# A change to a kernel

A Trainium2 kernel in Tile. Each change is traced through the code before it is run; then its result is given, and at the end why.

## The inputs

From the reference program:

~~~python
D_MODEL = 1024
BATCH = 1
SEQ = 1024
DEPTH = 1
PLE_DIM = 256
MLA_HEADS = 8
QK_NOPE = 64
QK_ROPE = 32
V_HEAD = 64
Q_LORA = 384
KV_LORA = 256
ROPE_THETA = 10000.0
Q_BLOCK = 128
SSM_WIDTH = 512
SSM_GROUP = 16
SSM_GROUPS = SSM_WIDTH // SSM_GROUP
SSM_STATE = 64
DT_MIN = 1e-3
DT_MAX = 1e-1
D_FF = 2816
LN_EPS = 1e-5
RMS_EPS = 1e-6
ALPHA = (2.0 * DEPTH) ** 0.25
BETA = (8.0 * DEPTH) ** -0.25
MLA_WIDTH = MLA_HEADS * V_HEAD
SPLIT_POINTS = (Q_LORA,
                Q_LORA + KV_LORA,
                Q_LORA + KV_LORA + QK_ROPE,
                Q_LORA + KV_LORA + QK_ROPE + SSM_WIDTH,
                Q_LORA + KV_LORA + QK_ROPE + SSM_WIDTH + D_MODEL)
IN_COLS = Q_LORA + KV_LORA + QK_ROPE + SSM_WIDTH + 2 * D_MODEL
_first_inputs = first_inputs
_narrow_inputs = first_inputs
CTX_LEN = 256
GRID_W = 64
N_MIXERS = 4
BRANCH_W = D_MODEL // 2
MIX_W = N_MIXERS * BRANCH_W
HEAD_DIM = 64
N_HEADS_A = BRANCH_W // HEAD_DIM
A_CONV = 4
RG_C = 8.0
B_CONV = 3
def setup_inputs(seed=0):
    out = dict(first_inputs(seed))
    for name, value in second_inputs(seed + 1).items():
        if name != "x":
            out[name + "_2"] = value
    return out
def setup_inputs(seed=0):
    import zlib
    import numpy as np
    out = dict(_drawn_inputs(seed))
    spreads = {}
    factors = {'ctx_2': 64.0,
     'c_ctx_2': 64.0,
     'mod_b_2': 8.0,
     'norm_g_2': 8.0,
     'a_wr_2': 64.0,
     'a_br_2': 64.0,
     'a_wi_2': 52.696,
     'a_bi_2': 64.0,
     'a_lam_2': 40.088,
     'b_conv_2': 3.737,
     'c_conv_2': 25.252,
     'c_ln_g_2': 200.0,
     'c_ln_b_2': 200.0,
     'c_pw_2': 7.765,
     'c_pw_b_2': 200.0,
     'd_w_2': 4.682,
     'd_b_2': 200.0,
     'd_scale_2': 31.169,
     'a_conv_2': 8.0}
    for name, (base, spread) in spreads.items():
        noise = np.random.default_rng([zlib.crc32(name.encode()), seed]).standard_normal(out[name].shape)
        drawn = base * np.exp(spread * noise) if base else spread * noise
        out[name] = __import__('jax').numpy.asarray(drawn.astype(out[name].dtype))
    for name, factor in factors.items():
        out[name] = (out[name] * factor).astype(out[name].dtype)
    return out
~~~

## The kernel

This version passes the check below. Parts that the changes do not touch are left out, as marked.

~~~python
from contextlib import ExitStack
import numpy as np
import concourse.bass as bass
import concourse.tile as tile
from concourse import mybir
F32 = mybir.dt.float32
F32R = mybir.dt.float32r
I32 = mybir.dt.int32
AF = mybir.ActivationFunctionType
ALU = mybir.AluOpType
AX = mybir.AxisListType
PSUM = bass.MemoryType.PSUM
DRAM = bass.MemoryType.DRAM
P = 128
S = 1024
D = 1024
# ... lines 17 to 20 left out
ALPHA = 2.0 ** 0.25
LN_EPS = 1e-5
RMS_EPS = 1e-6
class Net:
    def __init__(self, tc, I, ctx):
        self.tc, self.nc, self.I, self.ctx = tc, tc.nc, I, ctx
        nc = self.nc
        self.const = ctx.enter_context(tc.tile_pool(name="const", bufs=1))
        self.stream = ctx.enter_context(tc.tile_pool(name="stream", bufs=1))
        self.ps = ctx.enter_context(tc.tile_pool(name="ps", bufs=1, space=PSUM))
        self.dram = ctx.enter_context(tc.tile_pool(name="dram", bufs=1, space=DRAM))
# ... lines 32 to 37 left out
    def uid(self, s):
        self.n += 1
        return f"{s}_{self.n}"
# ... lines 41 to 44 left out
    def pool(self, name, side=None):
        return self.tc.tile_pool(name=self.uid(name), bufs=1, side=side, reuse_waits="tile")
# ... lines 47 to 52 left out
    def raw(self, src, shape, part=None):
        t = self.stream.tile(shape, F32, tag="raw", bufs=3, name=self.uid("raw"))
# ... lines 55 to 85 left out
        for _ in range(3):
# ... lines 87 to 97 left out
    def norm_rows(self, xs, q, eps=LN_EPS):
# ... lines 99 to 121 left out
    def bcast_row(self, pool, row, scale, tag, t=None):
        n = row.shape[-1]
        if t is None:
            t = pool.tile([P, n], F32, tag=tag, name=self.uid(tag))
        self.nc.sync.dma_start(t, row.to_broadcast([P, n]))
        if scale != 1.0:
            self.nc.scalar.mul(t, t, scale)
        return t
# ... lines 130 to 156 left out
    def second_half(self, tiles, xc, f0, pool, g=None, b=None):
        v = self.nc.vector
        def piece(k):
            fs = []
            for i in range(2):
                fs.append(pool.tile([P, HALF], F32, tag="F", bufs=3, name=self.uid("F")))
                self.feature_tile(tiles, k + 4 * i, fs[i], g, b, False)
            f1, f2 = fs
            put = lambda i, x: self.split(x, hi=xc[i][0][:, k], lo=xc[i][1][:, k])
            put(2, f2)
            d = f0[:, k]
            v.tensor_tensor(out=d, in0=d, in1=f1, op=ALU.subtract)
            put(3, d)
            v.tensor_tensor(out=f1, in0=f1, in1=f2, op=ALU.subtract)
            put(5, f1)
            v.tensor_tensor(out=d, in0=d, in1=f2, op=ALU.add)
            put(4, d)
            z = f0[:, k + 4]
            v.tensor_tensor(out=z, in0=d, in1=z, op=ALU.subtract)
            put(6, z)
# ... lines 177 to 179 left out
    def up_lead(self, eq, wa, xc):
        nc, v = self.nc, self.nc.vector
        q = []
        for j in range(2):
            a = self.dn()
            self.mm12(a, wa[j], range(4), xc[0], True, True)
            q.append(self.half_tile(eq, "q", 4))
            nc.scalar.copy(q[j], a)
        s = self.half_tile(eq, "s11", 2)
        for j in range(2):
            a = self.dn()
            self.mm12(a, wa[j], range(4, 8), xc[1], True, True)
            o = self.half_tile(self.stream, "raw", 3) if j else s
# ... lines 193 to 198 left out
    def up_half(self, j, w, p, xc, eq, ep, s, lead):
        nc, v = self.nc, self.nc.vector
        L, U = slice(0, 4), slice(4, 8)
        cols = lambda f: w[:, f * P:(f + 1) * P].rearrange("(k p) m -> p k m", p=P)
        r0 = self.raw(cols(2 * p), [P, KD, P])
        wa = None if lead else self.split(r0)
        r1 = self.raw(cols(2 * p + 1), [P, KD, P])
        S = ep.tile([P, KD, P], F32, tag="S", bufs=2, name=self.uid("S"))
# ... lines 207 to 235 left out
        be = self.up()
        b, e = be[:, :HALF], be[:, HALF:]
# ... lines 238 to 254 left out
    def ffn_up(self, w1, w3, xc, eq, ep, hd, leads, tick):
        nc, v = self.nc, self.nc.vector
        hf, hs = hd
        for p in range(NF // 2):
            s = {}
            lead = leads[p] if p < len(leads) else None
# ... lines 261 to 271 stand in the diff
            v.tensor_tensor(out=g1, in0=s[0, 1], in1=s[1, 1], op=ALU.subtract)
            put(1, g1)
            v.tensor_tensor(out=g2, in0=g1, in1=s[0, 0], op=ALU.subtract)
            put2(0, g2)
            v.tensor_tensor(out=s[0, 1], in0=s[0, 0], in1=s[0, 1], op=ALU.subtract)
            put2(1, s[0, 1])
            put(2, s[1, 0])
            v.tensor_tensor(out=g2, in0=g2, in1=s[1, 0], op=ALU.add)
            put(3, g2)
            tick()
    def ffn_spill(self):
        if not hasattr(self, "hd"):
# ... lines 284 to 290 stand in the diff
        units = [(i, min(2, NP - i)) for i in range(0, NP, 2)]
        wv = w2.rearrange("(q j p) m -> j p q m", j=2, p=P)
        rp = vr.enter_context(self.pool("vr", side="right"))
        V = {}
        for k in ((0, 0), (1, 1), (0, 1)):
            V[k] = rp.tile([P, NP, HALF], F32, name=self.uid("V"))
# ... lines 297 to 301 left out
        def product(i, k, out, add=None, also=None):
            for u, (p0, n) in enumerate(units):
# ... lines 304 to 308 left out
                z = fp.tile([P, 2, 2, HALF], F32R, tag="v", bufs=2, name=self.uid("v"))
                self.split(V[k][:, ps], hi=z[:, 0, :n], lo=z[:, 1, :n])
                if i < 4:
                    h = self.split(self.raw(hf[i, :, ps], [P, n, HALF]))
                else:
                    h = [self.stream.tile([P, n, HALF], F32R, tag=tg, bufs=3, name=self.uid("h")) for tg in ("wh", "wl")]
                    for e in range(2):
                        nc.sync.dma_start(h[e].bitcast(F32), hs[i - 4, :, u, e, :n])
                for kk in range(n):
                    for t in range(4):
                        tk = slice(t * P, (t + 1) * P)
# ... lines 320 to 325 stand in the diff
        def odd():
            return [self.dn(), self.dn(), self.tr(), self.tr()]
        lo, hi = slice(0, HALF), slice(HALF, D)
        def ends(h):
            for t in range(h * 4, h * 4 + 4):
                x = self.stream.tile([P, D], F32, tag="raw", bufs=3, name=self.uid("res"))
                load(t, x)
                v.scalar_tensor_tensor(out=acc[t], in0=x, scalar=scale, in1=acc[t], op0=ALU.mult, op1=ALU.add)
            half(h)
# ... lines 335 to 337 left out
        V[1, 0] = fp.tile([P, NP, HALF], F32, name=self.uid("V"))
# ... lines 339 to 367 left out
        vr.close()
# ... lines 369 to 374 left out
G = 32
C16 = 16
T8 = 8
NCH = S // T8
GB = 4
PI2 = 2.0 * np.pi
class S5(Net):
# ... lines 382 to 408 left out
    def exact_exp(self, o, x, t):
# ... lines 410 to 412 left out
        self.round_to(n, r, 1.0 / np.log(2.0))
# ... lines 414 to 420 left out
    def exact_sincos(self, sn, cs, th, t):
        v = self.nc.vector
        m, r2, w, o = t
        self.round_to(m, th, 2.0 / np.pi)
        c1 = 1.5703125
        c2 = float((np.float32(np.pi / 2 - c1).view(np.int32) & np.int32(~0xFFF)).view(np.float32))
        self.reduce_by(th, m, (c1, c2, np.pi / 2 - c1 - c2))
# ... lines 428 to 437 left out
        for d, x, y in ((sn, w, o), (cs, o, w)):
            v.tensor_tensor(out=d, in0=y, in1=x, op=ALU.subtract)
            v.tensor_tensor(out=d, in0=d, in1=th, op=ALU.mult)
            v.tensor_tensor(out=d, in0=d, in1=x, op=ALU.add)
        v.tensor_scalar(out=r2, in0=r2, scalar1=4.0, scalar2=None, op0=ALU.is_equal)
        for d, one in ((sn, -1.0), (cs, 1.0)):
# ... lines 444 to 460 stand in the diff
        for i, nm in enumerate(("lam_re", "lam_im")):
            for d, s in enumerate("fb"):
                nc.sync.dma_start(rows[:, i, d * 64:(d + 1) * 64], I[f"ssm_{nm}_{s}"][0])
        for d, s in enumerate("fb"):
            nc.sync.dma_start(ldt[d * 64:(d + 1) * 64, :], I[f"ssm_log_dt_{s}"].to_broadcast([64, G]))
        nc.sync.dma_start(dT, I["ssm_d"][0].rearrange("g c -> c g"))
        yield "pe"
        pt = self.tr()
        for i in range(2):
            nc.tensor.transpose(pt[:, i * G:(i + 1) * G], rows[:, i, :], self.ident[:G, :G])
        v.tensor_copy(lam, pt[:, :2 * G].rearrange("p (a g) -> p a g", a=2))
        t = [w[:, i] for i in range(10)]
        dt, er = t[0], t[1]
        self.exact_exp(dt, ldt, t[2:5])
        yield
        v.tensor_tensor(out=t[5], in0=lam[:, 0], in1=dt, op=ALU.mult)
        self.exact_exp(er, t[5], t[2:5])
        yield
# ... lines 479 to 482 left out
        yield
# ... lines 484 to 487 left out
        for m in (1, 2, 4):
            top = [pw[:, i, m:m + 1].to_broadcast([P, m, G]) for i in range(2)]
            self.cmul([pw[:, i, m + 1:2 * m + 1] for i in range(2)], [pw[:, i, 1:m + 1] for i in range(2)], top,
                      [sc[:, i, :m] for i in range(2)])
        yield
        r8 = self.s5_r8
        v.tensor_tensor(out=r8, in0=er, in1=er, op=ALU.mult)
        for _ in range(2):
# ... lines 496 to 501 left out
        yield
# ... lines 503 to 510 left out
        self.cmul([be[:, 0], be[:, 1]], (t[2], pw[:, 1, 1]), (t[8], t[9]), [t[0], t[5]])
        v.tensor_scalar(out=t[8], in0=u[1], scalar1=-1.0, scalar2=None, op0=ALU.mult)
        self.cmul([f[:, 0], f[:, 1]], [pw[:, 0, 1], pw[:, 1, 1]], [u[0], t[8]], [t[0], t[5]])
        yield
        for i in range(2):
            asc = pw[:, i, 0:8, :]
            v.tensor_copy(po[0:64, i], asc[0:64])
            v.tensor_copy(po[64:128, i], asc[64:128, ::-1])
        v.tensor_scalar(out=u[1][0:64], in0=u[1][0:64], scalar1=-1.0, scalar2=None, op0=ALU.mult)
        for tab in (Bt, A):
# ... lines 521 to 524 left out
        for tab, lim in ((Bt, 16), (A, 8)):
            m = 1
            while m < lim:
                cb = [z.unsqueeze(1).to_broadcast([P, m, G]) for z in cur]
# ... lines 529 to 534 left out
                k += 1
                yield
        for tab, m in ((Bt, 16), (A, 8)):
            for i in range(2):
                v.tensor_tensor(out=nn[:, i, :m], in0=tab[:, i], in1=tab[:, i], op=ALU.mult)
            v.tensor_tensor(out=nn[:, 0, :m], in0=nn[:, 0, :m], in1=nn[:, 1, :m], op=ALU.add)
            v.tensor_scalar(out=nn[:, 0, :m], in0=nn[:, 0, :m], scalar1=-0.5, scalar2=1.5, op0=ALU.mult, op1=ALU.add)
# ... lines 542 to 558 stand in the diff
                    nc.sync.dma_start(B[d * 64:(d + 1) * 64, i], I[f"ssm_b_{nm}_{s}"][0, gs].rearrange("g p c -> p g c"))
                    nc.sync.dma_start(crow[:, i, d * 64:(d + 1) * 64], I[f"ssm_c_{nm}_{s}"][0, gs].rearrange("g c p -> (g c) p"))
            yield "pe"
            pt = self.tr()
            for i in range(2):
                nc.tensor.transpose(pt[:, i * 64:(i + 1) * 64], crow[:, i, :], self.ident[:64, :64])
            nc.scalar.copy(C.rearrange("p a g c -> p (a g c)"), pt[:, :2 * 64])
            bc = lambda z: [z[:, i, gs].unsqueeze(2).to_broadcast([P, GB, C16]) for i in range(2)]
            pair = lambda z: [z[:, 0], z[:, 1]]
            self.cmul(pair(bb), bc(be), pair(B), s2)
            self.cmul(pair(Br), bc(f), pair(bb), s2)
            yield
            def powers(tab, coef, o):
                pw = [tab[:, i, :, gs].rearrange("p t g -> p g t").unsqueeze(3).to_broadcast([P, GB, T8, C16])
                      for i in range(2)]
                cf = [coef[:, i].unsqueeze(2).to_broadcast([P, GB, T8, C16]) for i in range(2)]
                return self.cmul_parts([v4(z) for z in o], pw, cf, [v4(z) for z in s4])
            for g, what in zip(powers(po[:, :, ::-1], Br, R[:2]), (None, "pe")):
                g()
                yield what
            for i in range(2):
                pt = self.tr()
                for g in range(GB):
                    nc.tensor.transpose(pt[:, g * P:(g + 1) * P], R[i][:, g * P:(g + 1) * P], self.ident)
                z = R[2 if i == 0 else 0]
                nc.scalar.copy(z, pt)
                nc.sync.dma_start(sd[b, :, i, :], z)
                yield
            wre, wim = R[1], R[2]
            for g in powers(po, C, (wre, wim)):
                g()
                yield
            nc.scalar.mul(wim, wim, -1.0)
# ... lines 592 to 599 stand in the diff
            pk = self.tr()
            for g in range(GB):
                c = slice(g * P, (g + 1) * P)
                nc.tensor.matmul(pk[:64, c], lhsT=bd[0][:, g, :], rhs=wre[:, c], start=True, stop=False)
                nc.tensor.matmul(pk[:64, c], lhsT=bd[1][:, g, :], rhs=wim[:, c], start=False, stop=True)
            kr = R[0][:64].rearrange("p (g x) -> p g x", g=GB)
            nc.scalar.copy(R[0][:64], pk[:64])
            v.tensor_tensor(out=dg, in0=self.ident[:C16, :C16].unsqueeze(1).to_broadcast([C16, GB, C16]),
                            in1=dT[:, gs].unsqueeze(2).to_broadcast([C16, GB, C16]), op=ALU.mult)
            v.tensor_copy(kb0, kr[32:48, :, P - C16:P])
            v.tensor_tensor(out=kr[0:16, :, 0:C16], in0=kr[0:16, :, 0:C16], in1=dg, op=ALU.add)
            v.tensor_tensor(out=kr[0:16, :, 0:C16], in0=kr[0:16, :, 0:C16], in1=kb0, op=ALU.add)
            M = sd[b, :, 6, :].rearrange("p (g x) -> p g x", g=GB)
            for t in range(T8):
                rw = slice(t * C16, (t + 1) * C16)
                nc.sync.dma_start(M[rw, :, t * C16:], kr[0:C16, :, :P - t * C16])
                if t:
                    nc.sync.dma_start(M[rw, :, :t * C16], kr[32:32 + C16, :, (7 - t) * C16:7 * C16])
            yield
            ta = [A[:, i, :, gs].rearrange("p a g -> p g a").unsqueeze(3).to_broadcast([P, GB, 8, 16]) for i in range(2)]
            tb = [Bt[:, i, :, gs].rearrange("p b g -> p g b").unsqueeze(2).to_broadcast([P, GB, 8, 16]) for i in range(2)]
            for g in self.cmul_parts([vk(z) for z in R[1:]], ta, tb, [vk(z) for z in s4]):
                g()
                yield
            for i in range(2):
                nc.sync.dma_start(sd[b, :, 4 + i, :], R[1 + i])
            yield
    def s5_load(self, b, pool, sd, ud):
        tab = pool.tile([P, 7, GB * NCH], F32, tag="s5b_tab", bufs=2, name=self.uid("s5b_tab"))
        self.nc.sync.dma_start(tab, sd[b])
        U = pool.tile([P, GB, NCH], F32, tag="s5b_U", bufs=2, name=self.uid("s5b_U"))
        for t in range(T8):
            self.nc.sync.dma_start(U[t * C16:(t + 1) * C16],
                                   ud[b * GB * C16:(b + 1) * GB * C16, t, :].rearrange("(g c) k -> c g k", c=C16))
        return tab, U
    def s5_batch(self, b, pool, tab, U, zd):
        nc, v = self.nc, self.nc.vector
        g0 = b * GB
        gs = slice(g0, g0 + GB)
        N = GB * NCH
        L = NCH + 2
        def tl(shape, tag, bufs=1, dt=F32):
            return pool.tile(shape, dt, tag="s5b_" + tag, bufs=bufs, name=self.uid("s5b_" + tag))
        wiT, wre, wim, T, M = [tab[:, 0], tab[:, 1]], tab[:, 2], tab[:, 3], [tab[:, 4], tab[:, 5]], tab[:, 6]
        s4 = [tl([P, N], "t0"), tl([P, N], "t1")]
        pv = self.up()
        V = [pv[:, :HALF], pv[:, HALF:]]
        for i in range(2):
            for g in range(GB):
                c = slice(g * P, (g + 1) * P)
                nc.tensor.matmul(V[i][:, c], lhsT=wiT[i][:, c], rhs=U[:, g, :], start=True, stop=True)
        R = [tl([P, GB, L], "R0"), tl([P, GB, L], "R1")]
        dec = tl([P, GB, L], "dec", 2)
        nc.scalar.copy(dec, self.s5_r8[:, gs].unsqueeze(2).to_broadcast([P, GB, L]))
        v.memset(dec[0:64, :, 0:1], 0.0)
        v.memset(dec[64:128, :, L - 1:L], 0.0)
        k3 = lambda z: z.rearrange("p (g k) -> p g k", g=GB)
        for i in range(2):
            v.memset(R[i][:, :, 0:1], 0.0)
            v.memset(R[i][:, :, L - 1:L], 0.0)
        self.cmul([R[i][:, :, 1:L - 1] for i in range(2)], [k3(V[0]), k3(V[1])], [k3(z) for z in T],
                  [k3(z) for z in s4])
        flat = lambda z: z.rearrange("p g k -> p (g k)")
        n = GB * L
        Sp = []
        for i in range(2):
            o = tl([P, n + 2], f"O{i}")
            v.tensor_tensor_scan(out=o[0:64, 2:n + 2], data0=flat(dec)[0:64], data1=flat(R[i])[0:64],
                                 initial=0.0, op0=ALU.mult, op1=ALU.add)
            v.tensor_tensor_scan(out=o[64:128, 0:n][:, ::-1], data0=flat(dec)[64:128][:, ::-1],
                                 data1=flat(R[i])[64:128][:, ::-1], initial=0.0, op0=ALU.mult, op1=ALU.add)
            Sp.append(o)
        sp = [o[:, 2:n + 2].rearrange("p (g k) -> p g k", g=GB)[:, :, :NCH] for o in Sp]
        X = [tl([P, N], "w0"), tl([P, N], "w1")]
        T3, x3, t3 = [k3(z) for z in T], [k3(z) for z in X], [k3(z) for z in s4]
# ... lines 675 to 678 left out
        py = self.dn()
        for g in range(GB):
            c = slice(g * P, (g + 1) * P)
            nc.tensor.matmul(py[:, c], lhsT=M[:, c], rhs=U[:, g, :], start=True, stop=False)
            nc.tensor.matmul(py[:, c], lhsT=wre[:, c], rhs=X[0][:, c], start=False, stop=False)
            nc.tensor.matmul(py[:, c], lhsT=wim[:, c], rhs=X[1][:, c], start=False, stop=True)
        z = tl([P, GB, NCH], "z")
        nc.scalar.activation(out=z.rearrange("p g k -> p (g k)"), in_=py, func=AF.Gelu_apprx_tanh)
        for t in range(T8):
            nc.sync.dma_start(zd[g0 * C16:(g0 + GB) * C16, t, :].rearrange("(g c) k -> c g k", c=C16),
                              z[t * C16:(t + 1) * C16])
H = 8
SCALE = 96.0 ** -0.5
class Mid(S5):
    def load_vecs(self, names):
        nc, I = self.nc, self.I
        chunks, cur = [], []
        for nm in names:
            n = int(np.prod(I[nm].shape)) // P
            if sum(c[1] for c in cur) + n > P:
                chunks.append(cur)
                cur = []
            cur.append((nm, n))
        chunks.append(cur)
        V = self.const.tile([P, len(chunks), P], F32, name="vecs")
        self.vec = {}
        for i, ch in enumerate(chunks):
            r = self.stream.tile([P, P], F32, tag="raw", bufs=3, name=self.uid("vrow"))
            o = 0
            for nm, n in ch:
                a = I[nm]
                if len(a.shape) > 1:
                    dims = " ".join("abcdef"[:len(a.shape)])
                    a = a.rearrange(f"{dims} -> ({dims})")
                nc.sync.dma_start(r[o:o + n, :], a.rearrange("(n p) -> n p", p=P))
                self.vec[nm] = V[:, i, o:o + n]
# ... lines 715 to 727 left out
    def mm_cols2(self, w, c0, K, xh, xl):
# ... lines 729 to 733 left out
        for h in range(2):
            self.pump(999 if h else 4)
            p = self.up()
            for j in range(2):
                self.mm3(p[:, j * HALF:(j + 1) * HALF],
                         [((a[j][0][:, k], a[j][1][:, k]), (xh(k, h), xl(k, h))) for k in range(K)])
                if self.beside:
                    self.beside()
# ... lines 742 to 748 stand in the diff
                               p[:, j * HALF:(j + 1) * HALF].rearrange("p (k t) -> p t k", t=T8))
        for j in range(2):
            nc.sync.dma_start(ud[(i + j) * P:(i + j + 1) * P], ts[j])
    def latents(self, xT, apool, gpool):
        nc, w = self.nc, self.I["w_in"][0]
        xh = lambda k, h: xT[h][0][:, k]
        xl = lambda k, h: xT[h][1][:, k]
        lat = []
        for i in range(5):
# ... lines 758 to 760 left out
            lat.append(t)
        r = self.raw(w[:, 640:672].rearrange("(k p) m -> p k m", p=P), [P, KD, 32])
        n0 = self.split(r)
        wide = [self.stream.tile([P, KD, P], F32R, tag=tg, bufs=3, name=self.uid("kr")) for tg in ("wh", "wl")]
        for o, z in zip(wide, n0):
# ... lines 766 to 777 left out
    def gates(self, xT, gpool, gd, s5_step):
        nc, w = self.nc, self.I["w_in"][0]
        for i in range(16):
            p = self.mm_cols(w, 1184 + i * P, KD, lambda k, h: xT[h][0][:, k], lambda k, h: xT[h][1][:, k])
            t = gpool().tile([P, S], F32, tag="g", bufs=2, name=self.uid("g"))
            nc.scalar.activation(out=t, in_=p, func=AF.Tanh, scale=0.5)
# ... lines 784 to 791 left out
    def rms_latents(self, lat, tmp):
# ... lines 793 to 802 left out
        def scale(tmp):
# ... lines 804 to 820 left out
        return [lambda p, k=k: squares(k, p) for k in range(5)] + [scale] + \
            [lambda p, a=a, h=h: apply(*a, h, p) for a in ((0, (0, 1, 2), "q_norm_g"), (1, (3, 4), "kv_norm_g")) for h in range(2)]
    def attention(self, lat, kr, rpool, lpool, apool):
        nc, v, I = self.nc, self.nc.vector, self.I
        ckv = [self.split(z, pool=rpool, tag=("c1h", "c1l"), bufs=2) for z in lat[3:]]
        keys = [[rpool.tile([P, S], F32R, name=self.uid("k")) for _ in range(2)] for _ in range(2)]
        wt = dict(pool=lpool, tag=("awh", "awl"), bufs=2)
# ... lines 828 to 830 left out
        half = lambda c, h: c[:, h * HALF:(h + 1) * HALF]
        q_of, v_of, kb_of = {}, {}, {}
        def prep_k(j, h, st):
# ... lines 834 to 839 left out
            self.mm3(p, [((w[0][:, k], w[1][:, k]), (half(ckv[k][0], h), half(ckv[k][1], h))) for k in range(2)])
# ... lines 841 to 860 left out
        def prep_q(h, n, st):
            if n == 0:
                r = self.raw(wuq[:, h, :].rearrange("(k p) d -> p k d", p=P), [P, 3, 96])
                w = [lpool.tile([P, 3, P], F32R, tag=tg, bufs=2, name=self.uid("wq")) for tg in wt["tag"]] if h else \
                    [self.stream.tile([P, 3, P], F32R, tag=tg, bufs=3, name=self.uid("wq")) for tg in ("wh", "wl")]
# ... lines 866 to 879 left out
        def preps(h):
            j, a = divmod(h, 2)
            L = []
# ... lines 883 to 932 left out
        def values(m):
# ... lines 934 to 936 left out
            if qq == 0 and a == 0:
                outs.append(apool.tile([P, S], F32, tag="lat", bufs=6, name=self.uid("at")))
            po = self.dn()
# ... lines 940 to 981 left out
class Mix(Mid):
    def ssm_glu(self, zd, X, ypool, gpool):
        nc, v, I = self.nc, self.nc.vector, self.I
# ... lines 985 to 1009 left out
    def ssm_out(self, y, gd, ypool, gpool, gs0):
        nc, v, I = self.nc, self.nc.vector, self.I
        cut = lambda z: lambda k, h: z[:, k, h * HALF:(h + 1) * HALF]
        out = []
        for i in range(0, 8, 2):
            gs = gs0 if i == 0 else [self.gate_rows(gpool, gd, 8 + i + j) for j in range(2)]
            for j in range(2):
                out.append(ypool.tile([P, S], F32, tag="yb", bufs=8, name=self.uid("yb")))
# ... lines 1018 to 1025 left out
        nc, v, I = self.nc, self.nc.vector, self.I
# ... lines 1027 to 1040 left out
    def rows_times(self, xT, w, r0, K, evac, per=0, groups=None, flush=True):
        row = r0 if callable(r0) else lambda k: r0 + k * P
        groups = groups or [[(g * 4 + j, n) for j in range(4)] for g in range(2) for n in range(2)]
        for ig, group in enumerate(groups):
# ... lines 1045 to 1050 left out
            for k in range(K):
# ... lines 1052 to 1054 left out
                else:
                    if k % 2 == 0:
# ... lines 1057 to 1059 left out
                        else:
                            r = self.raw(w[o0:o0 + P, cs], [P, 2, HALF], 0)
                            self.nc.sync.dma_start(r[:, 1], w[o1:o1 + P, cs])
                        w2 = self.split(r)
                    wh, wl = w2[0][:, k % 2], w2[1][:, k % 2]
                self.pump(per)
                for (t, n), o in zip(group, out):
# ... lines 1067 to 1069 left out
                    for m, (a, b) in enumerate(((xh, wl), (xl, wh), (xh, wh))):
                        self.nc.tensor.matmul(o, lhsT=a, rhs=b[:, c], start=k == 0 and m == 0, stop=k == K - 1 and m == 2)
            for (t, n), o in zip(group, out):
                evac(t, n, o)
    def gb_rows(self, pool, g, b, scale):
        return (self.bcast_row(pool, self.I[g], scale, "bg"), self.bcast_row(pool, self.I[b], scale, "bb"))
    def affine(self, x, gb, eng):
        eng.tensor_tensor(out=x, in0=x, in1=gb[0], op=ALU.mult)
        eng.tensor_tensor(out=x, in0=x, in1=gb[1], op=ALU.add)
    def norm_stage(self, acc, t, xT, g, b, pool, after, now=True, eps=LN_EPS):
# ... lines 1080 to 1082 left out
        L = [lambda: self.norm_stats(acc[t], q, t % 2)]
        if t % 2:
            L.append(lambda: self.norm_rows(acc[t - 1:t + 1], q, eps))
# ... lines 1086 to 1090 left out
        if t % 4 == 3:
            L = self.to_features(acc[t - 3:t + 1], xT[t // 4], self.vec[g], self.vec[b], pool)
# ... lines 1093 to 1099 left out
    def block1(self):
        nc, tc, v, I = self.nc, self.tc, self.nc.vector, self.I
        R = ExitStack()
        LS = ExitStack()
        self.ones = self.const.tile([P, 1], F32, name="ones")
        v.memset(self.ones, 1.0)
        ud = self.dram.tile([512, T8, NCH], F32, name="ud")
        zd = self.dram.tile([512, T8, NCH], F32, name="zd")
        gd = self.dram.tile([16, P, S], F32, name="gd")
        sd = self.dram.tile([G // GB, P, 7, GB * P], F32, name="sd")
        self.s5_r8 = self.const.tile([P, G], F32, name="s5_r8")
        xd = self.dram.tile([8, P, D], F32, name="xd")
        hd = self.ffn_spill()
        w1, w3, w2 = [I[f"ffn1_w{i}"][0] for i in (1, 3, 2)]
        xa = ExitStack()
# ... lines 1115 to 1117 left out
        q0 = ExitStack()
        tp = q0.enter_context(self.pool("x0", side="right"))
        xs = [tp.tile([P, D], F32, name=self.uid("xt")) for _ in range(4)]
        with self.pool("xin") as ip:
            xs += [ip.tile([P, D], F32, name=self.uid("xt")) for _ in range(4)]
            f0 = ip.tile([P, KD, HALF], F32, name="f0")
            def load_x(t, c=slice(0, D)):
                nc.sync.dma_start(xs[t][:, c], I["x"][0, t * P:(t + 1) * P, c])
            for c in (slice(0, HALF), slice(HALF, D)):
# ... lines 1127 to 1130 left out
            wa.append(self.wcols(w3, 0, KD))
# ... lines 1132 to 1135 left out
            wa.append(self.wcols(w1, 2 * P, KD))
# ... lines 1137 to 1139 left out
            L = self.second_half(xs[4:], xc, f0, ip)
# ... lines 1141 to 1143 left out
            wa.append(self.wcols(w3, 2 * P, KD))
            for f in L[1:]:
                f()
            leads.append(self.up_lead(eq, wa[2:], xc))
        with self.pool("ep") as ep:
            mods = [lambda: self.load_vecs(self.vec_names)] + self.modulation(ep)
            self.ffn_up(w1, w3, xc, eq, ep, hd, leads, lambda: mods and mods.pop(0)())
            while mods:
                mods.pop(0)()
        xa.close()
        q0.close()
        with self.pool("ffn1") as fp:
# ... lines 1156 to 1184 stand in the diff
        self.beside = tick
        self.u_cols(2, X, tp, "g", ud)
        lat, kr = self.latents(X, ap, tp)
        rms = self.rms_latents(lat, tp)
        s5 = []
        got = []
        def batch(b):
            if b < 7:
                got.append(self.s5_load(b + 1, s5[0], sd, ud))
            self.s5_batch(b, s5[0], *got.pop(0), zd)
# ... lines 1195 to 1211 stand in the diff
            with self.pool("att") as lp:
                att = self.attention(lat, kr, rp, lp, ap)
        R = ExitStack()
        xp = R.enter_context(self.pool("x", side="right"))
        X = self.new_xT(xp)
        with self.pool("mix") as mp:
            gs0 = [mp.tile([P, S], F32, tag="g2", bufs=3, name=self.uid("gb")) for _ in range(2)]
            with self.pool("glu") as gp:
                y = self.ssm_glu(zd, X, mp, gp)
# ... lines 1221 to 1223 left out
            X = self.new_xT(xp)
            with self.pool("ah") as hp:
                self.attn_out(att, yb, gd, X, hp, mp)
        LS.close()
        w1, w3, w2 = [I[f"ffn2_w{i}"][0] for i in (1, 3, 2)]
        xd2 = self.dram.tile([8, P, D], F32, name="xd2")
        xa = ExitStack()
# ... lines 1231 to 1236 left out
        q1, q2 = ExitStack(), ExitStack()
        p1 = q1.enter_context(self.pool("w1"))
        f0 = p1.tile([P, KD, HALF], F32, name="f0")
        acc = [p1.tile([P, D], F32, name=self.uid("acc")) for _ in range(4)]
        p2 = q2.enter_context(self.pool("w2"))
        acc = [p2.tile([P, D], F32, name=self.uid("acc")) for _ in range(4)] + acc
        self.bg += [lambda t=t: nc.sync.dma_start(acc[t], xd[t]) for t in range(8)]
        ln2 = (self.vec["ln2_g"], self.vec["ln2_b"])
        def norm2(t):
# ... lines 1246 to 1248 left out
            self.bg.append(lambda: self.norm_stats(acc[t], q, t % 2))
            if t % 2:
                def rows():
                    self.norm_rows(acc[t - 1:t + 1], q, 4 * LN_EPS)
                    for u in (t - 1, t):
                        nc.sync.dma_start(xd2[u], acc[u])
                self.bg.append(rows)
            if t == 3:
                self.bg += self.first_half(acc[:4], xc, f0, *ln2)
        def evac(t, n, p):
            c = slice(n * HALF, (n + 1) * HALF)
            v.scalar_tensor_tensor(out=acc[t][:, c], in0=acc[t][:, c], scalar=2 * ALPHA, in1=p, op0=ALU.mult, op1=ALU.add)
# ... lines 1261 to 1263 left out
        self.rows_times(X, I["w_out"][0], 0, KD, evac, per=1, groups=groups)
# ... lines 1265 to 1267 left out
        R.close()
        q0 = ExitStack()
        xbp = q0.enter_context(self.pool("xb", side="right"))
        xc.update({i: self.combo(xbp, i) for i in (4, 3, 5, 6, 2)})
        L = self.second_half(acc[4:], xc, f0, p1, *ln2)
# ... lines 1273 to 1275 left out
        wa.append(self.wcols(w3, 2 * P, KD))
        for f in L[1:]:
            f()
        leads.append(self.up_lead(eq, wa[2:], xc))
        q1.close()
        with self.pool("ep") as ep:
            mods = self.modulation(ep)
            self.ffn_up(w1, w3, xc, eq, ep, hd, leads, lambda: mods and mods.pop(0)())
            while mods:
                mods.pop(0)()
        xa.close()
        q0.close()
        self.lates = ExitStack()
        self.late = self.lates.enter_context(self.pool("late"))
        self.accs = ExitStack()
        self.accp = self.accs.enter_context(self.pool("acc"))
        acc = [self.accp.tile([P, D], F32, name=self.uid("acc")) for _ in range(8)]
        gb = {}
        for nm in ("tf", "tf"):
            self.accp.tile([P, HALF], F32, tag=nm, bufs=2, name=self.uid("tf"))
        R = ExitStack()
        X3 = []
        with self.pool("ffn2") as fp:
            def load(t, x):
# ... lines 1300 to 1306 stand in the diff
                if h == 0:
                    self.xp = R.enter_context(self.pool("x", side="right"))
# ... lines 1309 to 1315 stand in the diff
        return acc, X3
    def modulation(self, pool):
        return []
    vec_names = ["ln1_g", "ln1_b", "ln2_g", "ln2_b", "ln3_g", "ln3_b", "q_norm_g", "kv_norm_g"]
CTX = 256
W = 512
NB = W // P
WINDOWS = (2, 4, 8, 16)
class Block2(Mix):
# ... lines 1325 to 1327 left out
    def modulation(self, pool):
        nc, v, I = self.nc, self.nc.vector, self.I
        w = I["mod_w_2"][0]
        again = hasattr(self, "mod")
        if not again:
            self.hkd = self.dram.tile([KD, P, CTX], F32, name="hkd")
            self.gated_ = self.dram.tile([2, P, HALF], F32, name="gated")
# ... lines 1335 to 1338 left out
        def part(b, h):
            am = []
            c0 = b * D + h * HALF
            def two(k0):
                if k0 == 0:
                    am.extend(pool.tile([P, HALF], F32, tag=f"am{e}", name=self.uid("am")) for e in range(2 if b < 2 else 1))
                r2 = self.raw(w[k0 * P:(k0 + 2) * P, c0:c0 + HALF].rearrange("(k p) m -> p k m", p=P), [P, 2, HALF])
                for k in (k0, k0 + 1):
                    r = r2[:, k % 2]
                    for e, a in enumerate(am):
# ... lines 1349 to 1352 left out
            def end():
                p = self.tr()
                if b < 2:
                    for e, a in enumerate(am):
# ... lines 1357 to 1370 left out
        def begin():
            v.memset(onem, 1.0)
            for e, nm in enumerate(("c_2", "c_ctx_2")):
                nc.scalar.activation(out=sil[:, e], in_=self.vec[nm], func=AF.Silu)
# ... lines 1375 to 1379 left out
        def context(t):
            x = self.raw(I["ctx_2"][0, t * P:(t + 1) * P, :], [P, D])
# ... lines 1382 to 1386 left out
            v.tensor_scalar(out=q[:, 2:3], in0=q[:, 0:1], scalar1=1.0 / D, scalar2=RMS_EPS, op0=ALU.mult, op1=ALU.add)
            self.rsqrt(q[:, 3:4], q[:, 2:3], q[:, 4:5])
            nc.scalar.activation(out=x, in_=x, func=AF.Copy, scale=q[:, 3:4])
            for h in range(2):
                p = self.tr()
                f = pool.tile([P, HALF], F32, tag=f"am{h}", name=self.uid("am"))
                for j in range(4):
                    k, cs = h * 4 + j, slice(j * P, (j + 1) * P)
                    nc.tensor.transpose(p[:, cs], x[:, k * P:(k + 1) * P], self.ident)
                    nc.scalar.activation(out=f[:, cs], in_=p[:, cs], func=AF.Identity, scale=mod[:, 1, 1, k:k + 1],
# ... lines 1397 to 1403 left out
    def row_rms(self, x, junk):
# ... lines 1405 to 1407 left out
        v.tensor_scalar(out=q[:, 2:3], in0=q[:, 0:1], scalar1=1.0 / D, scalar2=RMS_EPS, op0=ALU.mult, op1=ALU.add)
        self.rsqrt(q[:, 3:4], q[:, 2:3], q[:, 4:5])
        return q[:, 3:4]
    def ple(self, acc, X3, X4, xd, vd, vkd):
        nc, v, I = self.nc, self.nc.vector, self.I
        self.gate = self.late.tile([P, 2, HALF], F32, name="gate").rearrange("p h m -> p (h m)")
        nc.sync.dma_start(self.gate.rearrange("p (h m) -> p h m", h=2), self.gated_.rearrange("h p m -> p h m"))
        with self.pool("ple") as pp:
# ... lines 1416 to 1425 left out
            gb = []
# ... lines 1427 to 1433 left out
            def affine(t, q):
                v.scalar_tensor_tensor(out=acc[t], in0=acc[t], scalar=q[:, 0:1], in1=gb[0], op0=ALU.subtract, op1=ALU.mult)
                v.scalar_tensor_tensor(out=acc[t], in0=acc[t], scalar=q[:, 3:4], in1=gb[1], op0=ALU.mult, op1=ALU.add)
                nc.sync.dma_start(xd[t], acc[t])
# ... lines 1438 to 1460 left out
    def b2_va(self, pp, X, vd, vkd):
# ... lines 1462 to 1466 left out
        def put(dst, src):
# ... lines 1468 to 1492 left out
        nc, v, I = self.nc, self.nc.vector, self.I
# ... lines 1494 to 1515 left out
        nc, v, I = self.nc, self.nc.vector, self.I
        r = pool.tile([P, 2, P], F32, tag="lw", bufs=1, name=self.uid("lw"))
        v.memset(r, 0.0)
        for e, nm in enumerate(("a_wr_2", "a_wi_2")):
# ... lines 1520 to 1522 left out
    def lru(self, pool, vp, n, i, d, init, out):
# ... lines 1524 to 1526 left out
        L = []
        def tmp(nm):
            st[nm] = pool.tile([P, S], F32, tag="ta", bufs=7, name=self.uid("lru"))[:, :n]
# ... lines 1530 to 1579 left out
        nc, v, I = self.nc, self.nc.vector, self.I
# ... lines 1581 to 1648 left out
    def chains(self, vd, vkd):
        nc, v, bp = self.nc, self.nc.vector, self.bp
        state = bp.tile([P, 2, NB], F32, name="state")
        L = []
        for n, src in ((CTX, vkd), (S, vd)):
            for i in range(NB):
                st = {}
                def load(i=i, st=st, n=n, src=src):
# ... lines 1657 to 1704 left out
        nc, v, I, bp = self.nc, self.nc.vector, self.I, self.bp
# ... lines 1706 to 1747 left out
        nc, v, I, bp = self.nc, self.nc.vector, self.I, self.bp
# ... lines 1749 to 1775 left out
    def tail(self, Y, xd, out):
        nc, v, I = self.nc, self.nc.vector, self.I
        with self.pool("fin") as fp:
            cw = [fp.tile([P, NB, S], F32R, name=self.uid("cw")) for _ in range(2)]
            acc = [fp.tile([P, D], F32, name=self.uid("xf")) for _ in range(8)]
            half = lambda: fp.tile([P, HALF], F32, tag="y", bufs=6, name=self.uid("y"))
# ... lines 1782 to 1894 left out
        acc, X3 = self.block1()
# ... lines 1896 to 1931 left out
~~~

## The check

Each version is built for the chip and then run in the instruction-level simulator with its race detector on. The run must end, and the outputs must be finite and agree with the reference within bounds. A version can fail by a data race, a semaphore race, a deadlock, NaN or inf, wrong values, a read of memory that it has not written, or a refusal by the build. The simulator fills memory that was never written with NaN and refuses most reads of bytes that still belong to an earlier tile. Tile gives a tile its slot at its first write; tiles of one tag take their slots in the order in which the code first writes them, while other ready work may be reordered; a deadlock over slots is found when the kernel is built.

## Change 1, to the kernel above

~~~diff
--- before.py
+++ after.py
@@ -261,11 +261,11 @@
             for j, w in enumerate((w1, w3)):
                 self.up_half(j, w, p, xc, eq, ep, s, lead)
                 tick()
-            put = lambda i, x: nc.sync.dma_start(hf[i, :, p], x)
+            put = lambda i, x: nc.scalar.dma_start(hf[i, :, p], x)
             def put2(i, x):
                 z = ep.tile([P, 2, HALF], F32R, tag="sp", bufs=2, name=self.uid("sp"))
                 self.split(x, hi=z[:, 0], lo=z[:, 1])
-                nc.sync.dma_start(hs[i, :, p // 2, :, p % 2], z.bitcast(F32))
+                nc.scalar.dma_start(hs[i, :, p // 2, :, p % 2], z.bitcast(F32))
             put(0, s[0, 0])
             put2(2, s[1, 1])
             g1, g2 = [self.half_tile(ep, "g", 2) for _ in range(2)]
@@ -284,7 +284,7 @@
             self.hd = (self.dram.tile([4, P, NF // 2, HALF], F32, name="hf"),
                        self.dram.tile([3, P, (NF // 2 + 1) // 2, 2, 2, HALF], F32, name="hs"))
         return self.hd
-    def ffn_down(self, fp, vr, acc, w2, hd, scale, load, half):
+    def ffn_down(self, fp, vr, acc, w2, hd, scale, load, half, tick=lambda: None):
         nc, v = self.nc, self.nc.vector
         hf, hs = hd
         NP = NF // 2
@@ -320,6 +320,7 @@
                         for m, (a, b) in enumerate(((0, 1), (1, 0), (0, 0))):
                             nc.tensor.matmul(out[t], lhsT=h[a][:, kk, tk], rhs=z[:, b, kk],
                                              start=u + kk + m == 0, stop=p0 + kk == NP - 1 and m == 2)
+                tick()
         def even():
             ps = [self.up() for _ in range(2)]
             return [ps[j // 2][:, (j % 2) * HALF:(j % 2 + 1) * HALF] for j in range(4)]
@@ -444,17 +445,20 @@
             v.scalar_tensor_tensor(out=w, in0=m, scalar=one, in1=r2, op0=ALU.is_equal, op1=ALU.add)
             v.tensor_scalar(out=w, in0=w, scalar1=-2.0, scalar2=1.0, op0=ALU.mult, op1=ALU.add)
             v.tensor_tensor(out=d, in0=d, in1=w, op=ALU.mult)
-    def s5_tables(self, pool, sd):
+    KEEP = 2240
+    def at(self, arena, o, shape):
+        n = int(np.prod(shape[1:]))
+        z = arena[:shape[0], o:o + n]
+        d = "abcd"[:len(shape) - 1]
+        return z.rearrange(f"p ({' '.join(d)}) -> p {' '.join(d)}", **dict(zip(d[1:], shape[2:])))
+    def table_views(self, arena):
+        at = lambda o, shape: self.at(arena, o, shape)
+        return (at(0, [P, 2, 8, G]), at(512, [P, 2, 16, G]), at(1536, [P, 2, T8, G]), at(2048, [P, 2, G]),
+                at(2112, [P, 2, G]), at(2176, [C16, G]))
+    def s5_setup(self, arena):
         nc, v, I = self.nc, self.nc.vector, self.I
-        arena = pool.tile([P, 6912], F32, name="arena")
-        def at(o, shape):
-            n = int(np.prod(shape[1:]))
-            z = arena[:shape[0], o:o + n]
-            d = "abcd"[:len(shape) - 1]
-            return z.rearrange(f"p ({' '.join(d)}) -> p {' '.join(d)}", **dict(zip(d[1:], shape[2:])))
-        A, Bt = at(0, [P, 2, 8, G]), at(512, [P, 2, 16, G])
-        po = at(1536, [P, 2, T8, G])
-        be, f, dT = at(2048, [P, 2, G]), at(2112, [P, 2, G]), at(2176, [C16, G])
+        at = lambda o, shape: self.at(arena, o, shape)
+        A, Bt, po, be, f, dT = self.table_views(arena)
         pw, sc8, w = at(2240, [P, 2, 9, G]), at(2816, [P, 2, 8, G]), at(3328, [P, 10, G])
         lam, ldt, sq = at(3648, [P, 2, G]), at(3712, [P, G]), at(3744, [P, 2, 2, G])
         sc, rows, nn = at(3872, [P, 2, 4, G]), at(4128, [G, 2, P]), at(3872, [P, 2, 16, G])
@@ -542,17 +546,24 @@
             for i in range(2):
                 v.tensor_tensor(out=tab[:, i], in0=tab[:, i], in1=nn[:, 0, :m], op=ALU.mult)
             yield
+    def s5_tables(self, arena, pool, sd, batches):
+        nc, v, I = self.nc, self.nc.vector, self.I
+        at = lambda o, shape: self.at(arena, o, shape)
+        A, Bt, po, be, f, dT = self.table_views(arena)
         N = GB * P
         B, bb, Br, C = [at(2240 + 128 * i, [P, 2, GB, C16]) for i in range(4)]
         s2 = [at(2752 + 64 * i, [P, GB, C16]) for i in range(2)]
         crow = at(2880, [64, 2, P])
         bd = [at(3136 + 256 * i, [P, GB, 64]) for i in range(2)]
         dg, kb0 = at(3648, [C16, GB, C16]), at(3712, [C16, GB, C16])
+        sets = (arena.shape[1] - 3840) // (3 * N)
         v4 = lambda z: z.rearrange("p (g t c) -> p g t c", g=GB, t=T8)
         vk = lambda z: z.rearrange("p (g a b) -> p g a b", g=GB, a=8)
-        for b in range(G // GB):
+        for i in range(2):
+            v.memset(bd[i], 0.0)
+        for b in batches:
             gs = slice(b * GB, (b + 1) * GB)
-            R = [at(3840 + N * (i + 3 * (b % 2)), [P, N]) for i in range(3)]
+            R = [at(3840 + N * (i + 3 * (b % sets)), [P, N]) for i in range(3)]
             s4 = [pool.tile([P, N], F32, tag="tf", bufs=2, name=self.uid("s4")) for _ in range(2)]
             for d, s in enumerate("fb"):
                 for i, nm in enumerate(("re", "im")):
@@ -592,8 +603,6 @@
             nc.sync.dma_start(sd[b, :, 2, :], wre)
             nc.sync.dma_start(sd[b, :, 3, :], wim)
             for i in range(2):
-                if b == 0:
-                    v.memset(bd[i], 0.0)
                 v.tensor_copy(bd[i][0:64, :, 0:C16], bb[0:64, i])
                 v.tensor_copy(bd[i][64:128, :, 32:32 + C16], bb[64:128, i])
             yield "pe"
@@ -742,7 +751,7 @@
             yield p
     def u_cols(self, i, xT, pool, tag, ud):
         nc, w = self.nc, self.I["w_in"][0]
-        ts = [pool.tile([P, T8, NCH], F32, tag=tag, bufs=2, name=self.uid("u")) for _ in range(2)]
+        ts = [pool.tile([P, T8, NCH], F32, tag=tag, bufs=3 if tag == "raw" else 2, name=self.uid("u")) for _ in range(2)]
         for h, p in enumerate(self.mm_cols2(w, 672 + i * P, KD, lambda k, h: xT[h][0][:, k], lambda k, h: xT[h][1][:, k])):
             for j in range(2):
                 nc.scalar.copy(ts[j][:, :, h * 64:(h + 1) * 64],
@@ -1156,29 +1165,49 @@
             acc = [fp.tile([P, D], F32, name=self.uid("acc")) for _ in range(8)]
             for nm in ("tf", "tf"):
                 fp.tile([P, HALF], F32, tag=nm, bufs=2, name=self.uid("tf"))
+            arena = fp.tile([P, 5376], F32, name="arena")
+            kd = self.dram.tile([P, self.KEEP], F32, name="kd")
+            def first_tables():
+                for r in self.s5_setup(arena):
+                    yield r
+                nc.sync.dma_start(kd, arena[:, :self.KEEP])
+                for r in self.s5_tables(arena, fp, sd, range(3)):
+                    yield r
+            tables = first_tables()
+            def tick(n=2):
+                for _ in range(n):
+                    if next(tables, "pe") == "pe":
+                        break
             gb = []
             def load(t, x):
                 nc.sync.dma_start(x, I["x"][0, t * P:(t + 1) * P, :])
             def keep(t):
-                self.affine(acc[t], gb, nc.gpsimd)
+                if not gb:
+                    z = fp.tile([P, 2, D], F32, tag="v", bufs=2, name=self.uid("gb"))
+                    for i, nm in enumerate(("ln1_g", "ln1_b")):
+                        gb.append(self.bcast_row(None, I[nm], 1.0, None, z[:, i]))
+                self.affine(acc[t], gb, nc.vector)
                 nc.sync.dma_start(xd[t], acc[t])
             X = []
             def half(h):
                 if h == 0:
-                    gb.extend(self.gb_rows(fp, "ln1_g", "ln1_b", 1.0))
                     xp = R.enter_context(self.pool("x", side="right"))
                     X.extend(self.new_xT(xp))
                 for t in range(h * 4, h * 4 + 4):
                     self.norm_stage(acc, t, X, "ln1_g", "ln1_b", fp, keep, eps=4 * LN_EPS)
-            self.ffn_down(fp, ExitStack(), acc, w2, hd, 2 * ALPHA, load, half)
-            self.u_cols(0, X, fp, "uc", ud)
+            self.ffn_down(fp, ExitStack(), acc, w2, hd, 2 * ALPHA, load, half, tick)
+            for _ in tables:
+                pass
+            self.u_cols(0, X, self.stream, "raw", ud)
         ap = LS.enter_context(self.pool("A"))
         self.rt = ap.tile([P, S], F32, name="rt")
         nc.sync.dma_start(self.rt[64:128], I["k_rope"])
         tabs = ExitStack()
         tp = tabs.enter_context(self.pool("tabs"))
-        tables = self.s5_tables(tp, sd)
-        def tick(n=5):
+        arena = tp.tile([P, 6912], F32, name="arena")
+        nc.sync.dma_start(arena[:, :self.KEEP], kd)
+        tables = self.s5_tables(arena, tp, sd, range(3, G // GB))
+        def tick(n=4):
             for _ in range(n):
                 if next(tables, "pe") == "pe":
                     break
@@ -1195,17 +1224,19 @@
         def step(i):
             if rms:
                 rms.pop(0)(s5[0] if s5 else tp)
-            if i == 7:
+            if i == 2:
                 self.beside = None
                 for _ in tables:
                     pass
                 tabs.close()
                 s5.append(tabs.enter_context(self.pool("s5")))
                 got.append(self.s5_load(0, s5[0], sd, ud))
-            if i > 8:
-                batch(i - 9)
+            if i >= 4 and i % 3 < 2:
+                batch(nb.pop(0))
+        nb = list(range(8))
         self.gates(X, lambda: s5[0] if s5 else tp, gd, step)
-        batch(7)
+        for b in nb:
+            batch(b)
         tabs.close()
         R.close()
         with self.pool("R", side="right") as rp:
@@ -1300,7 +1331,7 @@
                 if not gb:
                     gb[2] = self.gb_rows(self.accp, "ln2_g", "ln2_b", 1.0)
                 nc.sync.dma_start(x, xd2[t])
-                self.affine(x, gb[2], nc.gpsimd)
+                self.affine(x, gb[2], nc.vector)
             def half(h):
                 if h == 1:
                     gb[3] = self.gb_rows(self.accp, "ln3_g", "ln3_b", 1.0)
@@ -1309,7 +1340,7 @@
                     X3.extend(self.new_xT(self.xp))
                 for t in range(h * 4, h * 4 + 4):
                     self.norm_stage(acc, t, X3, "ln3_g", "ln3_b", self.accp,
-                                    lambda u: self.affine(acc[u], gb[3], nc.gpsimd), eps=4 * LN_EPS)
+                                    lambda u: self.affine(acc[u], gb[3], nc.vector), eps=4 * LN_EPS)
             self.ffn_down(fp, ExitStack(), acc, w2, hd, 2 * ALPHA, load, half)
             self.pump()
         self.R = R
~~~

### Trace

1. The diff, hunk by hunk.
 - `ffn_up`: the spill DMAs into `hf` and `hs` move from `nc.sync` to `nc.scalar`.
 - `ffn_down`: new `tick` argument, called once per unit `u` inside `product`.
 - `s5_tables` is split. `at` and `table_views` become methods, `KEEP = 2240`, and `s5_setup(arena)` builds the tables.
 - `s5_tables(arena, pool, sd, batches)`: the `bd` memsets move before the loop, and `sets` is derived from the arena width.
 - `u_cols`: 3 slots when the tag is "raw".
 - `block1`, ffn1: an `arena` of [128, 5376], a DRAM tile `kd` of [128, 2240], generator `first_tables`, `gb` in tag "v", affine on vector, `u_cols(0)` in `self.stream`.
 - `block1`, tabs: a new arena of [128, 6912] reloaded from `kd`; batches 3..7; `tick(n=4)`.
 - `step`: tables end at i == 2, and batches follow a new schedule.
 - ffn2: affine on vector.

2. Spill queue. `nc.scalar.dma_start(hf[i, :, p], x)` is an ordinary copy. The Trainium skill's DMA page makes ACT a hardware-descriptor issuer like SP, so no cast or accumulate rule is touched: `z.bitcast(F32)` matches the destination dtype. The later reads of `hf` and `hs` are ordered by Tile, since both are tiles of the `dram` pool. Legal.

3. Affine on vector. `eng.tensor_tensor(out=x, in0=x, in1=gb[0], ...)` has SBUF operands on all 128 partitions starting at 0, so both inputs start in the same quadrant. Closed.

4. `gb` in tag "v". `z = fp.tile([P, 2, D], F32, tag="v", bufs=2)` takes 2·1024·4 = 8192 bytes; the product's `[P, 2, 2, HALF]` takes 2·2·512·4 = 8192 as well. Could holding one of the two slots stop the products? Each product unit makes one `v` tile and finishes with it in the same trip, so one slot suffices. `bcast_row(None, I[nm], 1.0, None, z[:, i])` never touches `pool` or `tag`, because `if t is None` is false. Both halves are written before `affine` reads them.

5. `u_cols(0, X, self.stream, "raw", ud)`. `[P, 8, 128]` F32 is 4096 bytes, the size of other "raw" tiles such as `[P, D]`. The two `ts` tiles hold two of three slots until the `ud` DMAs, leaving one for other raw tiles. Whether anything needs two at once depends on lines 729 to 733 and on `bg`, which are left out; nothing printed shows a cycle.

6. Batch schedule. `i >= 4 and i % 3 < 2` over 0..15 gives i = 4, 6, 7, 9, 10, 12, 13, 15: eight batches, so `nb` is empty afterwards. `got` receives load 0 at i == 2 and load b+1 inside batch b < 7, so every `got.pop(0)` finds an entry. Tables are drained at i == 2, before the first batch.

7. Arena widths. First arena: (5376 − 3840) // 1536 = 1 set, and `R` covers 3840..5376 exactly. Second: (6912 − 3840) // 1536 = 2 sets, ending at 6912. Setup's `nn` covers 3872 to 3872 + 2·16·32 = 4896, inside 5376. In bounds.

8. The `bd` memset. `bd` occupies 3136..3648, overlapping setup's `sc8` and `w`. The memset runs after setup's last use in program order, and Tile orders it within the same arena tile. The second arena gets its own memset. Closed.

9. Slots of tag "tf". In `fp`, `s4` takes both "tf" slots while batches 0..2 run. Could feature work also want "tf" from `fp` and wait in a cycle? The reservation `fp.tile([P, HALF], F32, tag=nm, bufs=2)` hints that it does, but `to_features` and lines 339 to 367 are left out. This stays a possibility that the printed code cannot decide.

10. Space of `fp`: arena +21504 bytes, "bg"/"bb" −8192, "uc" −8192, so +5120 net. The total cannot be formed from the printed lines.

11. Now the save: `nc.sync.dma_start(kd, arena[:, :self.KEEP])`. It reads all 128 partitions of columns 0..2239. Who wrote each byte? `A` 0..511, `Bt` 512..1535, `po` 1536..2047 (both partition halves written by the `tensor_copy` pair), `be` 2048..2111 and `f` 2112..2175 all span P = 128 partitions.

12. `dT` is `at(2176, [C16, G])`, and `at` uses `arena[:shape[0], o:o + n]`: partitions 0..15, columns 2176..2207. Its only printed write is `nc.sync.dma_start(dT, I["ssm_d"][0].rearrange("g c -> c g"))`, 16 rows by 32 columns. Partitions 16..127 of those columns belong to no view.

13. Columns 2208..2239 lie between `dT` and `pw`, which starts at 2240. Does another view cover them? Setup's other named views begin at 2240, 2816, 3328, 3648, 3712, 3744, 3872, 4128 and 3872. None reaches below 2240, and no memset of `arena` precedes the save. Lines left out inside setup could in principle write there, but every printed name has its place elsewhere.

14. Did the earlier version read those bytes? It never copied the arena whole; it read `dT` only as `dT[:, gs]` over 16 partitions. The save is therefore the first read of 112·32 + 128·32 = 7680 float words that nothing shown has written. `arena` lies in pool `ffn1`, opened after "x0", "xin" and "ep" have held tiles, so the bytes are either still marked as an earlier tile's or NaN fill. The read is refused in the first case and is of unwritten memory in the second. Reloading into the second arena would only spread the same values; later uses again touch only `dT`'s 16 rows.

15. Forecast. The save to `kd` reads unwritten columns on every schedule, since no ordering can supply a writer. A "tf" slot cycle or lack of space would come earlier, at build, but neither is shown. A NaN report from the copied fill is the weaker alternative. The expected first failure is the read of unwritten or stale arena bytes.

Verdict before the run: it reads memory that it has not written, or goes out of bounds (chance of passing: 9 in 100).

### Result

The version read memory that it had not written, or went out of bounds.

~~~text
RuntimeError: Attempt to read data for sbuf tensor arena_3610 (id: 475) accessed memory that's potentially conflicting with
  - onem_467 (line 1369, 
~~~

## Trying a fix

Steps 11 to 14 found this: `arena_3610` (id 475) is read by the save to `kd`, and `onem_467` (line 1369) is the earlier tile on its unwritten bytes. The message is cut after that line number. Columns 2176 to 2239 need a writer ahead of `dT`.

~~~diff
--- before.py
+++ after.py
@@ -1169,4 +1169,5 @@
             kd = self.dram.tile([P, self.KEEP], F32, name="kd")
             def first_tables():
+                nc.vector.memset(arena[:, 2176:self.KEEP], 0.0)
                 for r in self.s5_setup(arena):
                     yield r
~~~

The memset covers all 128 partitions of the 64 unwritten columns, and the later `dT` DMA overwrites 16 by 32 of them in order, so the save and reload see only written bytes. No space or slot is added, and the build already passed. The remaining risk is a fault the early stop hid, in the `kd` reload, the two arena layouts or the new batch schedule. Chance of passing: 86 in 100.

The patched version passed the check.

The run confirms that the conflict lay in columns 2176 to 2239; nothing ran on a chip. Each saved byte now has a writer, but the patch only quiets the check: by the printed code the tables never use the bytes that it fills, so the results are the same without it. "The 64 unwritten columns" is loose to the point of false: `dT` wrote 16 rows of the first 32. It gives up only a `memset` and the wait of the `dT` DMA on it. Saving columns 0 to 2175 and loading `dT` again from `ssm_d` would also serve.

## Why change 1 failed

The rule that decides is the check's refusal of a read of bytes that still belong to an earlier tile. It applies byte by byte, so a tile that is partly written does not cover its gaps. The save is the first operation to read the arena across its views. Before the change no printed copy took a block of columns across the views, and the printed read of `dT` takes 16 rows, so the gaps were never read.

On a chip, by the code, only the checker objects: stale padding would go to `kd` and back, and the table views read just 16 rows of `dT`. Not run.

The trace in hindsight. Steps 11 to 14 decided it, and their 7680 words recount correctly. Step 14 left open stale bytes or NaN fill; the message settles it as stale bytes, at least where `onem_467` lay. Step 13 rested partly on setup lines left out; the patched version, which changes only what happens to these columns, passes and bears it out. The doubts of steps 9 and 10, a "tf" slot cycle and the space in `fp`, rested on left-out lines; the program was built and ran to this read, and the patched version passes with both unchanged. Step 5's doubt over "raw" slots closes the same way. Step 6's eight batches recount correctly.

To carry over. When a change saves or moves a hand-packed arena as one block, compare the saved range, in columns and in partitions, with what each view writes, including narrow views and gaps before the next one.
